# A change to a kernel

A Trainium2 kernel in raw Bass. Each change is traced through the code before it is run; then its result is given, and at the end why.

## The inputs

From the reference program:

~~~python
D_MODEL = 1024
BATCH = 1
SEQ = 256
DEPTH = 1
HEAD_DIM = 64
N_Q_HEADS = 8
N_KV_HEADS = 2
Q_PER_KV = N_Q_HEADS // N_KV_HEADS
ATTN_WIDTH = N_Q_HEADS * HEAD_DIM
KV_WIDTH = N_KV_HEADS * HEAD_DIM
WINDOW = 128
ATT_BLOCK = 128
CHUNK = 128
N_SG_GROUPS = 8
SG_GROUP_DIM = 64
SG_WIDTH = N_SG_GROUPS * SG_GROUP_DIM
SPLIT_SIZES = (ATTN_WIDTH, KV_WIDTH, KV_WIDTH, SG_WIDTH, SG_WIDTH, D_MODEL, D_MODEL)
IN_WIDTH = sum(SPLIT_SIZES)
SPLIT_POINTS = tuple(int(v) for v in np.cumsum(SPLIT_SIZES)[:-1])
N_EXPERTS = 32
TOP_K = 4
D_EXPERT = D_MODEL
SWIGLU_LIMIT = 7.0
SWIGLU_ALPHA = 1.702
MOE_BLOCK = 256
NORM_EPS = 1e-6
kernel_name = 'hybrid_gmlp_swa_sink_moe_block'
_drawn_inputs = setup_inputs
def setup_inputs(seed: int = 0) -> dict:
    key = jax.random.key(seed)
    ks = jax.random.split(key, 28)
    L, D, E, I = DEPTH, D_MODEL, N_EXPERTS, D_EXPERT
    nrm = lambda k, shape, s: jax.random.normal(k, shape, jnp.float32) * s
    gain = lambda k, shape: 1.0 + 0.05 * jax.random.normal(k, shape, jnp.float32)
    return {
        'x': nrm(ks[0], (BATCH, SEQ, D), 1.0),
        'c': nrm(ks[1], (BATCH, D), 1.0),
        'w_mod': nrm(ks[2], (L, D, 6 * D), D ** -0.5),
        'b_mod': nrm(ks[3], (L, 6 * D), 0.02),
        'g_pre_mix': gain(ks[4], (L, D)),
        'g_post_mix': gain(ks[5], (L, D)),
        'w_in': nrm(ks[6], (L, D, IN_WIDTH), D ** -0.5),
        'b_in': nrm(ks[7], (L, IN_WIDTH), 0.02),
        'attn_sinks': nrm(ks[8], (L, N_Q_HEADS), 0.5),
        'sg_ln_g': gain(ks[9], (L, SG_WIDTH)),
        'sg_ln_b': nrm(ks[10], (L, SG_WIDTH), 0.02),
        'sg_w': nrm(ks[11], (L, N_SG_GROUPS, CHUNK, CHUNK), CHUNK ** -0.5),
        'sg_b': gain(ks[12], (L, N_SG_GROUPS, CHUNK)),
        'w_br_attn': nrm(ks[13], (L, ATTN_WIDTH, D), ATTN_WIDTH ** -0.5),
        'w_br_sg': nrm(ks[14], (L, SG_WIDTH, D), SG_WIDTH ** -0.5),
        'w_out': nrm(ks[15], (L, D, D), D ** -0.5),
        'b_out': nrm(ks[16], (L, D), 0.02),
        'g_pre_ffn': gain(ks[17], (L, D)),
        'g_post_ffn': gain(ks[18], (L, D)),
        'w_router': nrm(ks[19], (L, D, E), D ** -0.5),
        'b_router': nrm(ks[20], (L, E), 0.01),
        'w_mlp1': nrm(ks[21], (L, E, D, 2 * I), D ** -0.5),
        'b_mlp1': nrm(ks[22], (L, E, 2 * I), 0.02),
        'w_mlp2': nrm(ks[23], (L, E, I, D), I ** -0.5),
        'b_mlp2': nrm(ks[24], (L, E, D), 0.02),
    }
def setup_inputs(seed=0):
    import zlib
    import numpy as np
    out = dict(_drawn_inputs(seed))
    spreads = {}
    factors = {'b_mlp1': 5.979, 'b_mlp2': 8.0}
    for name, (base, spread) in spreads.items():
        noise = np.random.default_rng([zlib.crc32(name.encode()), seed]).standard_normal(out[name].shape)
        drawn = base * np.exp(spread * noise) if base else spread * noise
        out[name] = __import__('jax').numpy.asarray(drawn.astype(out[name].dtype))
    for name, factor in factors.items():
        out[name] = (out[name] * factor).astype(out[name].dtype)
    return out
~~~

## The kernel

This version passes the check below. Parts that the changes do not touch are left out, as marked.

~~~python
from contextlib import ExitStack
import numpy as np
import concourse.bass as bass
import concourse.mybir as mybir
F32 = mybir.dt.float32
I32 = mybir.dt.int32
ACT = mybir.ActivationFunctionType
ALU = mybir.AluOpType
AX = mybir.AxisListType
P = 128
SEQ, D = 256, 1024
TT = SEQ // P
KT = D // P
HEADS, KV_HEADS, HD = 8, 2, 64
GROUPS, SGW = 8, 512
EXPERTS, TOP_K = 32, 4
BLK = 32
MAX_BLOCKS = SEQ // BLK
HALF = 512
NQ, QW = 4, D // 4
QUARTER = 32
ALPHA, LIMIT, EPS = 1.702, 7.0, 1e-6
SLOTS, PIECE = 6, KT * D
FRONT_SLOTS = 3
FAR = 1.0e30
MASKED = -1.0e30
UNROUTED = 10000.0
MOD_EARLY, IN_PIECES, MOD_LATE = [0, 1], [2, 3, 4, 5], [6, 7, 8, 9]
BR_PIECE, OUT_PIECE, FRONT_PIECES = 10, 11, 12
V_C, V_GPREMIX, V_BQ, V_BK, V_BU, V_BG, V_ROWS = 0, 8, 16, 20, 21, 25, 41
def layer_program(nc, t, out):
    ctx = ExitStack()
    with ctx:
        def sb(name, shape, dt=F32):
            return ctx.enter_context(nc.sbuf_tensor(name, shape, dt))
        def sem(name):
            return ctx.enter_context(nc.semaphore(name))
        W = sb("weight_slots", [P, SLOTS, KT, D])
        h2 = sb("h2", [P, TT, D])
        ident = sb("ident", [P, P])
        slot_iota = sb("slot_iota", [P, SEQ])
        b1q = sb("b1q", [P, HALF])
        posx = sb("posx", [P, TT, EXPERTS])
        gates = sb("gates", [P, TT, EXPERTS])
        order = sb("order", [P, EXPERTS], I32)
        nblk = sb("nblk", [P, EXPERTS], I32)
# ... lines 47 to 50 left out
        xg_rows, xgT, gbuf, sig, lbuf, actT, y_sb = (work_sb[:, i, :] for i in range(7))
        gm = sb("gm", [P, TT, P])
        mod_late = sb("mod_late", [P, 2, HALF])
        post_rows = sb("post_rows", [P, 2, HALF])
        small = sb("small", [P, 456])
        work_flat = work_sb[:].rearrange("p a b -> p (a b)")
# ... lines 57 to 64 stand in the diff
            n = int(np.prod(dims))
            a = front[:, place[0]:place[0] + n]
            place[0] += n
# ... lines 68 to 74 left out
        sg_rows = front[:, 4096:4096 + GROUPS * P].rearrange("p (g s) -> p g s", g=GROUPS)
# ... lines 76 to 81 left out
        at = place[0] - 2 * TT * D
        pT = front[:, at:at + 24 * P].rearrange("p (i q) -> p i q", i=24)
        at = place[0]
# ... lines 85 to 90 left out
        rows = front[:, at:at + 4 * D].rearrange("p (r n) -> p r n", r=4)
        L1 = fb(HEADS, 2 * P)
        at = place[0] - KT * SEQ
        mT = front[:, at:at + KT * SEQ].rearrange("p (k s) -> p k s", k=KT)
        mod_early = front[:, at:at + HALF]
# ... lines 96 to 102 left out
        modT = fb(16)
# ... lines 104 to 124 left out
        def scols(*dims):
            n = int(np.prod(dims))
            sm[0] += n
            assert sm[0] <= 456
            a = small[:, sm[0] - n:sm[0]]
# ... lines 130 to 141 stand in the diff
        big = banks[:, 4:8, :]
        bigf = big.rearrange("p b n -> p (b n)")
        mod_ps = banks[:, 3, :]
        bank_g, bank_l, bank_y, bank_x = (banks[:, b, 0:QW] for b in range(4))
        turned_g = bank_g
        y_ps = bigf.rearrange("p (t n) -> p t n", t=TT)
        sums = big.rearrange("p q (t n) -> p q t n", t=TT)
        park = nc.dram_tensor("parked", (P, (TT + 1) * D), F32).ap()
# ... lines 150 to 158 stand in the diff
        cact_ready, csig_ready = sem("cact_ready"), sem("csig_ready")
        k_swapped = sem("k_swapped")
        root_in, root_out = sem("root_in"), sem("root_out")
        mod_full, mod_ready = sem("mod_full"), sem("mod_ready")
        mod_evac, modT_full, late_in, lgT_full, lgT_ready = map(sem, (
            "mod_evac", "modT_full", "late_in", "lgT_full", "lgT_ready"))
        hT_dve, hT_act = sem("hT_dve"), sem("hT_act")
        z_full, z_evac = sem("z_full"), sem("z_evac")
        scores_full, logits_ready, probs_exp, probs_ready = map(sem, (
            "scores_full", "logits_ready", "probs_exp", "probs_ready"))
        negm_ready, sink_exp = sem("negm_ready"), sem("sink_exp")
        pT_full, pT_evac = sem("pT_full"), sem("pT_evac")
        att_full, att_evac = sem("att_full"), sem("att_evac")
        vsg_biased, vsg_gelu, vsg_ready, v_ready = map(sem, (
            "vsg_biased", "vsg_gelu", "vsg_ready", "v_ready"))
        mix_full, ysg_ready = sem("mix_full"), sem("ysg_ready")
        mod_rows_ready, rowb_full, rowb_evac = map(sem, (
            "mod_rows_ready", "rowb_full", "rowb_evac"))
        br_full, merged_ready = sem("br_full"), sem("merged_ready")
        y_full, y_biased, ysq_ready = sem("y_full"), sem("y_biased"), sem("ysq_ready")
        x1_ready, x1sq_ready, h2_ready = sem("x1_ready"), sem("x1sq_ready"), sem("h2_ready")
        h2T_full, h2T_evac = sem("h2T_full"), sem("h2T_evac")
        logits_full, lg_ready = sem("logits_full"), sem("lg_ready")
        negtop_ready, gexp_ready, chosen_ready = map(sem, (
# ... lines 183 to 189 stand in the diff
            sem, ("sel_ready", "gsel_ready", "bsel_ready", "pool_waits", "g_ready", "l_ready",
                  "gl_ready", "act_ready"))
        xg_evac, xgT_ready, gm_ready, sig_ready, actT_ready, res_ready = map(sem, (
            "xg_evac", "xgT_ready", "gm_ready", "sig_ready", "actT_ready", "res_ready"))
        gather_full, xturn_full, gm_full, g_full, l_full, aturn_full, res_full, combined = map(
            sem, ("gather_full", "xturn_full", "gm_full", "g_full", "l_full", "aturn_full",
                  "res_full", "combined"))
        reloaded, fsq_ready, out_ready, out_done = map(sem, (
# ... lines 198 to 200 left out
        w_mod, w_in = piece(t["w_mod"][0]), piece(t["w_in"][0])
# ... lines 202 to 218 left out
        def _(sp):
            for n in range(FRONT_PIECES):
                s = n % FRONT_SLOTS
                if n >= FRONT_SLOTS:
# ... lines 223 to 232 stand in the diff
                    sp.dma_start(W[:, s, :, 0:b - a], w_in[:, :, a:b]).then_inc(slot_full[s], 16)
                elif n in MOD_LATE:
                    a = (n - MOD_LATE[0] + 2) * D
                    sp.dma_start(W[:, s], w_mod[:, :, a:a + D]).then_inc(slot_full[s], 16)
                elif n == BR_PIECE:
                    sp.dma_start(W[:, s, 0:4], w_br_attn).then_inc(slot_full[s], 16)
                    sp.dma_start(W[:, s, 4:8], w_br_sg).then_inc(br_sg_full, 16)
                else:
                    sp.dma_start(W[:, s], w_out).then_inc(slot_full[s], 16)
            def load(e, half, value):
                s = 3 * half
                sp.wait_ge(g_full, value)
                sp.dma_start(W[:, s], w1[e, :, :, 0:D]).then_inc(slot_full[s], 16)
                sp.wait_ge(l_full, value)
                sp.dma_start(W[:, s + 1], w1[e, :, :, D:2 * D]).then_inc(slot_full[s + 1], 16)
# ... lines 248 to 286 left out
        def _(pool):
# ... lines 288 to 316 left out
            def turns(first, end):
                with pool.Fori(first, end) as i:
# ... lines 319 to 321 left out
                    with pool.Fori(0, n) as c:
# ... lines 323 to 345 left out
                        pool.sem_inc(pool_waits, 1)
                        g.tensor_copy(bsel[:], ident[:, bass.ds(4 * e, 4)].unsqueeze(2)
                                      .to_broadcast([P, 4, BLK])).then_inc(bsel_ready, 1)
                        pool.reg_add(blk, blk, 1)
            turns(0, 2)
            pool.wait_ge(order_ready, 1)
# ... lines 352 to 354 left out
            pool.wait_ge(gsel_ready, total)
            pool.sem_inc(pool_waits, 1)
            g.memset(sel[:], 0.0).then_inc(sel_ready, 1)
# ... lines 358 to 367 stand in the diff
                (V_BQ, 4, b_in[:, 0:512]), (V_BK, 1, b_in[:, 512:640]),
                (V_BU, 4, b_in[:, 768:1280]), (V_BG, 16, b_in[:, 1792:3840])]
            for r, n, v in vec_loads:
                act.dma_start(vec_rows[r:r + n, :], v.rearrange("a (r c) -> (a r) c", c=P)
# ... lines 372 to 381 stand in the diff
                act.dma_start(dst, src.to_broadcast([P, src.shape[1]])).then_inc(cols_in, 16)
            for half in range(2):
                act.dma_start(sg_bias[half * HD:(half + 1) * HD],
                              t["sg_b"].rearrange("l (j h) t -> (l h) j t", h=2)[half:half + 1]
                              .to_broadcast([HD, 4, P])).then_inc(cols_in, 16)
            act.dma_start(wr, t["w_router"][0].rearrange("(k p) e -> p k e", p=P)).then_inc(cols_in, 16)
# ... lines 388 to 399 stand in the diff
            s.activation(csig, vecT[:, V_C:V_C + KT], ACT.Sigmoid).then_inc(csig_ready, 1)
            for m in range(TT):
# ... lines 402 to 404 left out
            def root(n, dst):
                act.wait_ge(root_in, n + 1)
# ... lines 407 to 415 stand in the diff
                last = s.activation(hT[:, k, :], bigf[:, k * SEQ:(k + 1) * SEQ], ACT.Identity,
                                    bias=modT[:, k:k + 1], scale=A1[:, k:k + 1])
# ... lines 418 to 423 left out
            def z_tile(r, dst, width, func, bias):
                act.wait_ge(z_full, r + 1)
                src = banks[:, r % 3, 0:width]
                if bias is None:
                    s.copy(dst, src).then_inc(z_evac, 1)
                else:
                    s.activation(dst, src, func, bias=bias).then_inc(z_evac, 1)
            def gate_tile(j):
                z_tile(15 + j, gate_sig[:, j, :], SEQ, ACT.Sigmoid, vecT[:, V_BG + j:V_BG + j + 1])
            def exps(b, L):
                act.wait_ge(negm_ready, 2 * b + 1)
                for h in range(HEADS):
                    last = s.activation(L[:, h, :], L[:, h, :], ACT.Exp, scale=0.125,
                                        bias=negm[:, b, h:h + 1], accum_out=den[:, b, h:h + 1])
# ... lines 438 to 461 left out
            for r in range(3):
                act.wait_ge(pT_full, r + 1)
                b = 2 * (r % 2)
                s.copy(pT[:, 8 * r:8 * r + 8, :].rearrange("p i q -> p (i q)"),
                       bigf[:, b * 512:(b + 2) * 512]).then_inc(pT_evac, 1)
            act.wait_ge(att_full, 1)
            s.copy(yattT.rearrange("p j s -> p (j s)"), bigf[:, 1024:2048]).then_inc(att_evac, 1)
            for i in range(2):
# ... lines 470 to 476 stand in the diff
                             accum_out=sumsq_y[:, m:m + 1]).then_inc(ysq_ready, 1)
                root(2 + 2 * m, rstd_y[:, m:m + 1])
                act.wait_ge(x1_ready, m + 1)
                s.activation(sq_scratch[:, m, :], x_sb[:, m, :], ACT.Square,
                             accum_out=sumsq_x1[:, m:m + 1]).then_inc(x1sq_ready, 1)
# ... lines 482 to 492 stand in the diff
                   banks[0:EXPERTS, 3, 0:SEQ]).then_inc(gT_ready, 1)
            for done in (xg_evac, xgT_ready, sig_ready, actT_ready):
                act.sem_inc(done, 1)
            act.wait_ge(table_ready, 1)
            blk = act.alloc_register("act_block")
            act.reg_mov(blk, 1)
            def gathered(count, read):
                act.wait_ge(gather_full, count)
                act.wait_ge(xturn_full, read)
                s.copy(xg_rows, bank_x).then_inc(xg_evac, 1)
                act.wait_ge(xturn_full, count)
                act.wait_ge(l_full, read)
                s.copy(xgT, bank_y).then_inc(xgT_ready, 1)
            gathered(2, 1)
            def turns(first, end):
                with act.Fori(first, end) as i:
                    n = act.value_load(nblk[0:1, bass.ds(i, 1)], min_val=1, max_val=MAX_BLOCKS)
                    with act.Fori(0, n) as _c:
# ... lines 511 to 518 left out
                        s.copy(gm[:].rearrange("p t q -> p (t q)"), turned_g).then_inc(gm_ready, 1)
                        act.wait_ge(aturn_full, this)
                        act.wait_ge(res_full, prev)
                        s.copy(actT, bank_l).then_inc(actT_ready, 1)
                        act.wait_ge(res_full, this)
                        act.wait_ge(combined, this)
                        s.copy(y_sb, bank_y).then_inc(res_ready, 1)
                        act.reg_add(blk, blk, 1)
            turns(0, 2)
# ... lines 528 to 533 stand in the diff
                s.activation(fsq_scratch[:, m, :].rearrange("p (q n) -> p q n", q=NQ),
                             sums[:, :, m, :], ACT.Square,
# ... lines 536 to 538 left out
        def _(dve):
            v = nc.vector
            steps = [0]
            def link(ins):
                steps[0] += 1
                ins.then_inc(dve_step, 1)
                dve.wait_ge(dve_step, steps[0])
            roots = [0]
            def rstd_of(dst, sq, n):
                link(v.tensor_scalar(dst, sq, 1.0 / n, EPS, ALU.mult, ALU.add))
# ... lines 549 to 554 stand in the diff
            rstd_of(rstd, sumsq, D)
            for m in range(TT):
# ... lines 557 to 563 stand in the diff
                                   in1=vecT[:, V_GPREMIX:V_GPREMIX + KT],
                                   op0=ALU.add, op1=ALU.mult).then_inc(mod_ready, 1)
            dve.wait_ge(mod_ready, 2)
# ... lines 567 to 574 left out
            v.tensor_tensor(v_tok, v_tok, bias_v.unsqueeze(1).to_broadcast([P, TT, P]),
                            ALU.add).then_inc(v_ready, 1)
            def logits(b, L, src, dist_b):
# ... lines 578 to 586 left out
                v.tensor_scalar(negm[:, b, :], mx[:, b, :], -0.125, None,
                                ALU.mult).then_inc(negm_ready, 1)
                dve.wait_ge(negm_ready, 2 * b + 1)
                v.scalar_tensor_tensor(out=sinkp[:, b, :], in0=sink8, scalar=0.125,
                                       in1=negm[:, b, :], op0=ALU.mult,
                                       op1=ALU.add).then_inc(negm_ready, 1)
            def probs(b, L, width):
                dve.wait_ge(probs_exp, b + 1)
                dve.wait_ge(sink_exp, b + 1)
                link(v.tensor_tensor(den[:, b, :], den[:, b, :], sinkp[:, b, :], ALU.add))
# ... lines 597 to 603 stand in the diff
                v.tensor_tensor(v_sg[:, m, :], v_sg[:, m, :], bias_vsg,
                                ALU.add).then_inc(vsg_biased, 1)
            logits(1, L0, bigf[:, 0:1024].rearrange("p (h k) -> p h k", h=HEADS), dist[:, P:2 * P])
# ... lines 607 to 611 left out
            for m in range(TT):
                link(v.tensor_scalar(v_sg[:, m, :], v_sg[:, m, :], mv[:, m, 0:1],
                                     ln_rstd[:, m:m + 1], ALU.subtract, ALU.mult))
                link(v.tensor_tensor(v_sg[:, m, :], v_sg[:, m, :], ln_g, ALU.mult))
# ... lines 616 to 640 stand in the diff
                    dve.wait_ge(merged_ready, n)
                src = banks[:, n % 3, :]
                v.tensor_tensor(mT[:, n, :], src[:, 0:SEQ], gate_sig[:, n, :],
                                ALU.mult).then_inc(dve_step, 1)
                v.tensor_tensor(branch, src[:, SEQ:2 * SEQ], gate_sig[:, 8 + n, :],
                                ALU.mult).then_inc(dve_step, 1)
                steps[0] += 2
                dve.wait_ge(dve_step, steps[0])
                v.tensor_tensor(mT[:, n, :], mT[:, n, :], branch, ALU.add).then_inc(merged_ready, 1)
            dve.wait_ge(rowb_evac, 4)
            for m in range(TT):
                one = slice(m, m + 1)
                for h in range(2):
                    dve.wait_ge(y_full, 2 * m + h + 1)
                    c = slice(h * 512, (h + 1) * 512)
                    v.tensor_tensor(xn[:, m, c], y_ps[:, m, c], bias_out[:, c],
                                    ALU.add).then_inc(y_biased, 1)
# ... lines 658 to 662 left out
                v.tensor_tensor(x_sb[:, m, :], x_sb[:, m, :], xn[:, m, :],
                                ALU.add).then_inc(x1_ready, 1)
                dve.wait_ge(x1sq_ready, m + 1)
                rstd_of(rstd_x1[:, one], sumsq_x1[:, one], D)
                link(v.scalar_tensor_tensor(out=h2[:, m, :], in0=x_sb[:, m, :],
                                            scalar=rstd_x1[:, one], in1=rows[:, 1, :],
                                            op0=ALU.mult, op1=ALU.mult))
# ... lines 670 to 702 stand in the diff
            v.tensor_tensor(gates[:], gates[:], gsum.unsqueeze(2).to_broadcast(wide),
                            ALU.mult).then_inc(gates_ready, 1)
            dve.wait_ge(pos_full, 1)
            pos_ps = banks[:, 2, 0:3 * EXPERTS].rearrange("p (t e) -> p t e", t=3)
# ... lines 707 to 721 stand in the diff
                "p (a b) -> p a b", a=R)
# ... lines 723 to 733 stand in the diff
                link(v.tensor_tensor(grid, grid, values.unsqueeze(1).to_broadcast(square),
                                     ALU.mult))
# ... lines 736 to 747 stand in the diff
                with dve.Fori(first, end) as i:
                    n = dve.value_load(nblk[0:1, bass.ds(i, 1)], min_val=1, max_val=MAX_BLOCKS)
# ... lines 750 to 772 left out
            for m in range(TT):
# ... lines 774 to 777 left out
                v.tensor_tensor(y_out[:, m, :], y_out[:, m, :], x1_back[:, m, :],
                                ALU.add).then_inc(out_ready, 1)
        @block.tensor
        def _(pe):
            mm, tr = nc.tensor.matmul, nc.tensor.transpose
            def piece_in(n):
                pe.wait_ge(slot_full[n % FRONT_SLOTS], 16 * (n // FRONT_SLOTS + 1))
                return W[:, n % FRONT_SLOTS]
            pe.wait_ge(consts_ready, 1)
            pe.wait_ge(vecs_in, 16 * 6)
            tr(banks[:, 0, 0:V_ROWS], vec_rows[0:V_ROWS, :],
# ... lines 789 to 800 stand in the diff
            modulation(0, MOD_EARLY[0])
            pe.wait_ge(xn_ready, TT)
            for k in range(KT):
# ... lines 804 to 808 left out
            pe.wait_ge(mod_evac, 1)
# ... lines 810 to 812 left out
            pe.wait_ge(sgw_in, 16)
# ... lines 814 to 823 left out
            def z_transposed(r, w, cols):
                b = z_bank(r)
                for k in range(KT):
                    last = mm(b[:, 0:SEQ], w[:, k, cols], hT[:, k, :], start=(k == 0),
                              stop=(k == KT - 1))
                last.then_inc(z_full, 1)
# ... lines 830 to 835 stand in the diff
                for k in range(KT):
                    last = mm(b[:, m * P:(m + 1) * P], hT[:, k, m * P:(m + 1) * P],
                              w[:, k, 640:768], start=(k == 0), stop=(k == KT - 1))
# ... lines 839 to 841 left out
            def scores(b, width):
# ... lines 843 to 845 left out
                for h in range(HEADS):
                    part = slice((h % 2) * HD, (h % 2 + 1) * HD)
                    keys = kT if h % 2 == h // 4 else kT_swapped
                    at = ((h % 2) * 4 + h // 2) * width
# ... lines 850 to 890 left out
            for h in range(HEADS):
                vh = slice((h // 4) * HD, (h // 4 + 1) * HD)
                rows_h = slice((h % 2) * HD, (h % 2 + 1) * HD)
                at = 1024 + (h // 2) * SEQ
# ... lines 895 to 901 left out
            for g in range(GROUPS):
                rows_g = slice((g % 2) * HD, (g % 2 + 1) * HD)
                for m in range(TT):
                    at = (g // 2) * SEQ + m * P
                    last = mm(bigf[rows_g, at:at + P], v_sg[:, m, g * HD:(g + 1) * HD], wT[:, g, :],
                              start=True, stop=True)
# ... lines 908 to 930 stand in the diff
                                  w[:, 4 * side + k, n * P:(n + 1) * P], src[:, k, :],
                                  start=(k == 0), stop=(k == 3))
                last.then_inc(br_full, 1)
            w = piece_in(OUT_PIECE)
            pe.wait_ge(merged_ready, KT)
            pe.wait_ge(rowb_evac, 4)
# ... lines 937 to 961 left out
            pe.wait_ge(chosen_ready, 1)
            pe.wait_ge(consts_ready, 5)
# ... lines 964 to 970 left out
            pe.wait_ge(gates_ready, 1)
            for m in range(TT):
# ... lines 973 to 983 stand in the diff
            pe.wait_ge(table_ready, 1)
            blk = pe.alloc_register("pe_block")
# ... lines 986 to 1004 left out
            def layer(bank, w, turned, bias_row, full):
# ... lines 1006 to 1009 left out
                for k in range(KT):
                    at = (k % 2) * P + (k // 2) * BLK
# ... lines 1012 to 1015 left out
            def expert_block(base, full):
# ... lines 1017 to 1042 left out
                pe.wait_ge(xgT_ready, following)
                pe.wait_ge(slot_full[base + 2], full)
                layer(bank_y, W[:, base + 2], actT, None, res_full)
# ... lines 1046 to 1053 stand in the diff
                                      max_val=MAX_BLOCKS)
                    first = FRONT_PIECES // FRONT_SLOTS + 1 if half == 0 else 1
                    full = pe.snap(16 * i + 16 * first)
# ... lines 1057 to 1059 left out
            pe.wait_ge(order_ready, 1)
# ... lines 1061 to 1063 left out
            pe.wait_ge(gm_ready, total)
            pe.wait_ge(res_ready, total)
# ... lines 1066 to 1082 left out
~~~

## The check

Each version is built for the chip and then run in the instruction-level simulator with its race detector on. The run must end, and the outputs must be finite and agree with the reference within bounds. A version can fail by a data race, a semaphore race, a deadlock, NaN or inf, wrong values, a read of memory that it has not written, or a refusal by the build. The simulator fills memory that was never written with NaN and refuses most reads of bytes that still belong to an earlier tile.

## Change 1, to the kernel above

~~~diff
--- before.py
+++ after.py
@@ -57,8 +57,8 @@
         U, ones = work_flat[:, 0:P], work_flat[:, P:2 * P]
         gT = work_flat[0:EXPERTS, 256:512].rearrange("p (t q) -> p t q", t=TT)
         lgT = work_flat[0:EXPERTS, 256:512]
-        wr = work_flat[:, 512:768].rearrange("p (k e) -> p k e", k=KT)
-        b2_sb = work_flat[0:EXPERTS, 768:1792]
+        b2_sb = work_flat[0:EXPERTS, 512:1536]
+        wr = work_flat[:, 1536:1792].rearrange("p (k e) -> p k e", k=KT)
         front = W[:, FRONT_SLOTS:SLOTS, :, :].rearrange("p s k n -> p (s k n)")
         place = [0]
         def fb(*dims):
@@ -130,12 +130,12 @@
             return a if len(dims) == 1 else a.rearrange("p (a b) -> p a b", a=dims[0])
         bias_router = scols(EXPERTS)
         revidx = scols(EXPERTS)
-        lg = scols(TT, EXPERTS)
-        picked = scols(TT, EXPERTS)
+        padded = scols(TT, EXPERTS + TOP_K)
+        largest = scols(TT, 2 * TOP_K)
         chosen = scols(TT, EXPERTS)
-        work = scols(TT, EXPERTS)
-        top, negtop, rank, gsum = scols(TT), scols(TT), scols(TT), scols(TT)
-        blocks_f = scols(EXPERTS)
+        negtop, gsum = scols(TT), scols(TT)
+        blocks_f, ends = scols(EXPERTS), scols(MAX_BLOCKS - 1)
+        warm = scols(1)
         key, place_f, flip = scols(EXPERTS - 2), scols(EXPERTS - 2), scols(EXPERTS - 2)
         sumsq_f, rstd_f = scols(TT), scols(TT)
         banks = ctx.enter_context(nc.psum_tensor("banks", [P, 8, 512], F32))
@@ -150,9 +150,11 @@
         slot_full = [sem(f"slot_full_{s}") for s in range(SLOTS)]
         br_sg_full = sem("br_sg_full")
         distance_ready = sem("distance_ready")
-        early_issued, rest_issued = sem("early_issued"), sem("rest_issued")
+        early_issued, rest_may_go = sem("early_issued"), sem("rest_may_go")
+        in_rest_full = sem("in_rest_full")
         x_in, vecs_in, bmod_in, sgw_in, cols_in = map(sem, (
             "x_in", "vecs_in", "bmod_in", "sgw_in", "cols_in"))
+        warm_ready = sem("warm_ready")
         consts_ready, masked_w = sem("consts_ready"), sem("masked_w")
         dve_step, act_step, pool_step = sem("dve_step"), sem("act_step"), sem("pool_step")
         sq_ready, xn_ready, xnT_full = sem("sq_ready"), sem("xn_ready"), sem("xnT_full")
@@ -183,7 +185,6 @@
             "negtop_ready", "gexp_ready", "chosen_ready"))
         pos_full, gates_ready, gT_full, gT_ready = map(sem, (
             "pos_full", "gates_ready", "gT_full", "gT_ready"))
-        b2_used = sem("b2_used")
         order_ready = sem("order_ready")
         table_ready, front_done, parked = sem("table_ready"), sem("front_done"), sem("parked")
         sel_ready, gsel_ready, bsel_ready, pool_waits, g_ready, l_ready, gl_ready, act_ready = map(
@@ -223,10 +224,14 @@
                     sp.wait_ge(*piece_done[n - FRONT_SLOTS])
                 if n == 1:
                     sp.wait_ge(early_issued, 1)
-                if n == 2:
-                    sp.wait_ge(rest_issued, 1)
                 if n in MOD_EARLY:
                     sp.dma_start(W[:, s], w_mod[:, :, n * D:(n + 1) * D]).then_inc(slot_full[s], 16)
+                elif n == IN_PIECES[0]:
+                    for h in range(2):
+                        sp.dma_start(W[:, s, :, h * HALF:(h + 1) * HALF],
+                                     w_in[:, :, h * HALF:(h + 1) * HALF]
+                                     ).then_inc((slot_full[s], in_rest_full)[h], 16)
+                    sp.sem_inc(rest_may_go, 1)
                 elif n in IN_PIECES:
                     a = (n - IN_PIECES[0]) * D
                     b = min(a + D, IN_W)
@@ -358,10 +363,9 @@
         @block.scalar
         def _(act):
             s = nc.scalar
-            def spread_rows(dst, src, done):
-                act.dma_start(dst[0:src.shape[0] // HALF * QUARTER],
-                              src.rearrange("(r n) -> r n", n=HALF).unsqueeze(1).to_broadcast(
-                                  [src.shape[0] // HALF, QUARTER, HALF])).then_inc(done, 16)
+            def spread_vector(dst, src, done):
+                act.dma_start(dst, src.rearrange("(q n) -> q n", n=QW).unsqueeze(1).to_broadcast(
+                    [NQ, QUARTER, QW])).then_inc(done, 16)
             b_in = t["b_in"]
             vec_loads = [
                 (V_C, 8, t["c"]), (V_GPREMIX, 8, t["g_pre_mix"]),
@@ -372,10 +376,12 @@
                               ).then_inc(vecs_in, 16)
             for m in range(TT):
                 act.dma_start(x_sb[:, m, :], x_dram[:, m, :]).then_inc(x_in, 16)
-            b_mod, row4 = t["b_mod"][0], 4 * HALF
-            spread_rows(mod_early, b_mod[0:row4], bmod_in)
+            b_mod = t["b_mod"][0]
+            for i in range(2):
+                spread_vector(mod_early[:, i * QW:(i + 1) * QW], b_mod[i * D:(i + 1) * D], bmod_in)
+            act.dma_start(sg_rows, t["sg_w"].rearrange("l g t s -> t (l g) s")).then_inc(sgw_in, 16)
             act.sem_inc(early_issued, 1)
-            act.dma_start(sg_rows, t["sg_w"].rearrange("l g t s -> t (l g) s")).then_inc(sgw_in, 16)
+            act.wait_ge(rest_may_go, 1)
             for dst, src in ((bias_v, b_in[:, 640:768]), (bias_vsg, b_in[:, 1280:1792]),
                              (ln_g, t["sg_ln_g"]), (ln_b, t["sg_ln_b"]), (bias_out, t["b_out"]),
                              (bias_router, t["b_router"]), (sink8, t["attn_sinks"])):
@@ -388,12 +394,13 @@
             act.dma_start(b2_sb, t["b_mlp2"][0]).then_inc(cols_in, 16)
             act.dma_start(b1q[:], t["b_mlp1"].rearrange("l e (n c) -> (l e n) c", c=HALF)
                           ).then_inc(cols_in, 16)
-            spread_rows(mod_late[:, 0, :], b_mod[row4:2 * row4], late_in)
-            spread_rows(mod_late[:, 1, :], b_mod[2 * row4:3 * row4], late_in)
-            spread_rows(post_rows[:, 0, :], t["g_post_mix"][0], late_in)
-            spread_rows(post_rows[0:2 * QUARTER, 1, :], t["g_pre_ffn"][0], late_in)
-            spread_rows(post_rows[2 * QUARTER:P, 1, :], t["g_post_ffn"][0], late_in)
-            act.sem_inc(rest_issued, 1)
+            for i in range(4):
+                spread_vector(mod_late[:, i // 2, (i % 2) * QW:(i % 2 + 1) * QW],
+                              b_mod[D * (i + 2):D * (i + 3)], late_in)
+            spread_vector(post_rows[:, 0, 0:QW], t["g_post_mix"][0], late_in)
+            spread_vector(post_rows[:, 1, 0:QW], t["g_pre_ffn"][0], late_in)
+            spread_vector(post_rows[:, 1, QW:2 * QW], t["g_post_ffn"][0], late_in)
+            act.wait_ge(warm_ready, 1)
             act.wait_ge(z_full, 1)
             s.copy(vecT[:, 0:V_ROWS], banks[:, 0, 0:V_ROWS]).then_inc(z_evac, 1)
             act.wait_ge(z_evac, 1)
@@ -407,9 +414,11 @@
                 s.activation(dst, dst, ACT.Sqrt).then_inc(root_out, 1)
             root(0, rstd)
             act.wait_ge(modT_full, 1)
-            s.copy(modT.rearrange("p (r j) -> p r j", r=4),
-                   mod_ps.rearrange("p (j r q) -> p r j q", j=4, r=4)[:, :, :, 0]
-                   ).then_inc(mod_ready, 1)
+            for i in range(2):
+                last = s.copy(modT[:, KT * i:KT * (i + 1)].rearrange("p (q j) -> p j q", j=2),
+                              mod_ps[:, QW * i:QW * (i + 1)].rearrange(
+                                  "p (j q n) -> p j q n", j=2, q=NQ)[:, :, :, 0])
+            last.then_inc(mod_ready, 1)
             act.wait_ge(xnT_full, 1)
             act.wait_ge(mod_ready, 2)
             for k in range(KT // 2, KT):
@@ -470,7 +479,8 @@
                 act.wait_ge(rowb_full, i + 1)
                 act.wait_ge(ysg_ready, 1)
                 for j, r in enumerate(((0, 2), (1, 3))[i]):
-                    s.copy(rows[:, r, :], bigf[:, j * D:(j + 1) * D]).then_inc(rowb_evac, 1)
+                    s.copy(rows[:, r, :].rearrange("p (q n) -> p q n", q=NQ),
+                           big[:, :, j * QW:(j + 1) * QW]).then_inc(rowb_evac, 1)
             for m in range(TT):
                 act.wait_ge(y_biased, 2 * m + 2)
                 s.activation(sq_scratch[:, m, :], xn[:, m, :], ACT.Square,
@@ -482,11 +492,12 @@
                 root(3 + 2 * m, rstd_x1[:, m:m + 1])
             act.wait_ge(h2T_full, 1)
             s.copy(hT.rearrange("p k s -> p (k s)"), bigf).then_inc(h2T_evac, 1)
+            s.activation(warm, warm, ACT.Exp).then_inc(act_step, 1)
             act.wait_ge(lgT_full, 1)
             s.copy(lgT, banks[0:EXPERTS, 0, 0:SEQ]).then_inc(lgT_ready, 1)
             act.wait_ge(negtop_ready, 1)
             for m in range(TT):
-                last = s.activation(gates[:, m, :], lg[:, m, :], ACT.Exp, bias=negtop[:, m:m + 1])
+                last = s.activation(gates[:, m, :], padded[:, m, 0:EXPERTS], ACT.Exp, bias=negtop[:, m:m + 1])
             last.then_inc(gexp_ready, 1)
             act.wait_ge(gT_full, 1)
             s.copy(gT.rearrange("p t q -> p (t q)"),
@@ -528,6 +539,8 @@
             act.wait_ge(order_ready, 1)
             turns(2, EXPERTS)
             total = act.snap(blk)
+            act.wait_ge(act_step, 1)
+            s.activation(warm, warm, ACT.Sqrt)
             act.wait_ge(combined, total + 1)
             act.wait_ge(reloaded, 16)
             for m in range(TT):
@@ -549,6 +562,8 @@
                 v.reciprocal(dst, dst).then_inc(root_in, 1)
                 roots[0] += 1
                 dve.wait_ge(root_out, roots[0])
+            v.memset(padded, FAR)
+            v.memset(warm, 1.0).then_inc(warm_ready, 1)
             dve.wait_ge(csig_ready, 1)
             v.tensor_tensor(cact, vecT[:, V_C:V_C + KT], csig, ALU.mult).then_inc(cact_ready, 1)
             dve.wait_ge(sq_ready, TT)
@@ -557,7 +572,7 @@
                 v.tensor_scalar(xn[:, m, :], x_sb[:, m, :], rstd[:, m:m + 1], None,
                                 ALU.mult).then_inc(xn_ready, 1)
             dve.wait_ge(mod_full, 2)
-            dve.wait_ge(bmod_in, 16)
+            dve.wait_ge(bmod_in, 16 * 2)
             v.tensor_tensor(mod_early, mod_early, mod_ps, ALU.add).then_inc(mod_evac, 1)
             dve.wait_ge(mod_ready, 1)
             v.scalar_tensor_tensor(out=A1, in0=modT[:, 8:16], scalar=1.0,
@@ -597,7 +612,8 @@
                 link(v.reciprocal(den[:, b, :], den[:, b, :]))
                 v.tensor_tensor(L, L, den[:, b, :].unsqueeze(2).to_broadcast([P, HEADS, width]),
                                 ALU.mult).then_inc(probs_ready, 1)
-            dve.wait_ge(consts_ready, 2)
+            dve.wait_ge(consts_ready, 4)
+            v.tensor_scalar(ends, slot_iota[:, 1:MAX_BLOCKS], float(BLK), 0.5, ALU.mult, ALU.add)
             logits(0, L1, bigf.rearrange("p (h k) -> p h k", h=HEADS), dist)
             dve.wait_ge(z_evac, 15)
             for m in range(TT):
@@ -616,25 +632,24 @@
                 v.tensor_tensor(v_sg[:, m, :], v_sg[:, m, :], ln_b, ALU.add).then_inc(vsg_ready, 1)
             probs(0, L1, 2 * P)
             probs(1, L0, P)
+            dve.wait_ge(late_in, 16 * 7)
+            dve.wait_ge(mod_full, 4)
+            link(v.tensor_tensor(mod_late[:, 0, :], mod_late[:, 0, :], mod_ps, ALU.add))
+            dve.sem_inc(mod_evac, 1)
+            v.tensor_tensor(mod_late[:, 0, 0:QW], mod_late[:, 0, 0:QW], post_rows[:, 0, 0:QW],
+                            ALU.mult).then_inc(mod_rows_ready, 1)
             dve.wait_ge(mix_full, 1)
             link(v.tensor_tensor(
                 ysgT.rearrange("p j (b q) -> p j b q", b=2),
                 bigf[:, 0:1024].rearrange("p (j b q) -> p j b q", j=4, b=2),
                 sg_bias.unsqueeze(2).to_broadcast([P, 4, 2, P]), ALU.add))
             v.tensor_tensor(ysgT, ysgT, uT, ALU.mult).then_inc(ysg_ready, 1)
-            dve.wait_ge(late_in, 16 * 5)
-            lo, hi = slice(0, P // 2), slice(P // 2, P)
-            dve.wait_ge(mod_full, 4)
-            link(v.tensor_tensor(mod_late[:, 0, :], mod_late[:, 0, :], mod_ps, ALU.add))
-            dve.sem_inc(mod_evac, 1)
-            v.tensor_tensor(mod_late[lo, 0, :], mod_late[lo, 0, :], post_rows[lo, 0, :],
-                            ALU.mult).then_inc(mod_rows_ready, 1)
             dve.wait_ge(mod_full, 6)
             link(v.tensor_tensor(mod_late[:, 1, :], mod_late[:, 1, :], mod_ps, ALU.add))
-            v.scalar_tensor_tensor(out=mod_late[lo, 1, :], in0=mod_late[lo, 1, :], scalar=1.0,
-                                   in1=post_rows[lo, 1, :], op0=ALU.add, op1=ALU.mult)
-            v.tensor_tensor(mod_late[hi, 1, :], mod_late[hi, 1, :], post_rows[hi, 1, :],
-                            ALU.mult).then_inc(mod_rows_ready, 1)
+            v.scalar_tensor_tensor(out=mod_late[:, 1, 0:QW], in0=mod_late[:, 1, 0:QW], scalar=1.0,
+                                   in1=post_rows[:, 1, 0:QW], op0=ALU.add, op1=ALU.mult)
+            v.tensor_tensor(mod_late[:, 1, QW:2 * QW], mod_late[:, 1, QW:2 * QW],
+                            post_rows[:, 1, QW:2 * QW], ALU.mult).then_inc(mod_rows_ready, 1)
             for n in range(KT):
                 dve.wait_ge(br_full, n + 1)
                 if n:
@@ -670,33 +685,25 @@
                 v.tensor_tensor(h2[:, m, :], h2[:, m, :], rows[:, 2, :],
                                 ALU.add).then_inc(h2_ready, 1)
             dve.wait_ge(logits_full, 1)
+            lg = padded[:, :, 0:EXPERTS]
             v.tensor_tensor(lg, banks[:, 1, 0:TT * EXPERTS].rearrange("p (t e) -> p t e", t=TT),
                             bias_router.unsqueeze(1).to_broadcast([P, TT, EXPERTS]),
                             ALU.add).then_inc(lg_ready, 1)
             dve.wait_ge(lg_ready, 1)
             dve.sem_inc(front_done, 1)
-            link(v.tensor_copy(work, lg))
             wide = [P, TT, EXPERTS]
-            for r in range(TOP_K):
-                link(v.tensor_reduce(top, work, AX.X, ALU.max))
-                if r == 0:
-                    v.tensor_scalar(negtop, top, -1.0, None, ALU.mult).then_inc(negtop_ready, 1)
-                link(v.tensor_tensor(picked, work, top.unsqueeze(2).to_broadcast(wide),
-                                     ALU.is_equal))
-                link(v.tensor_tensor(picked, picked, revidx.unsqueeze(1).to_broadcast(wide),
-                                     ALU.mult))
-                link(v.tensor_reduce(rank, picked, AX.X, ALU.max))
-                link(v.tensor_tensor(picked, revidx.unsqueeze(1).to_broadcast(wide),
-                                     rank.unsqueeze(2).to_broadcast(wide), ALU.is_equal))
-                if r == 0:
-                    link(v.tensor_copy(chosen, picked))
-                else:
-                    link(v.tensor_tensor(chosen, chosen, picked, ALU.add))
-                if r < TOP_K - 1:
-                    link(v.scalar_tensor_tensor(out=work, in0=picked, scalar=MASKED, in1=work,
-                                                op0=ALU.mult, op1=ALU.add))
-            dve.sem_inc(chosen_ready, 1)
+            for m in range(TT):
+                last = v.max(largest[:, m, :], padded[:, m, :])
+            link(last)
+            v.tensor_scalar(negtop, largest[:, :, TOP_K], -1.0, None, ALU.mult).then_inc(negtop_ready, 1)
             dve.wait_ge(gexp_ready, 1)
+            for m in range(TT):
+                last = v.match_replace(padded[:, m, :], largest[:, m, :], padded[:, m, :], MASKED)
+            link(last)
+            v.tensor_scalar(chosen, lg, MASKED, None, ALU.is_equal).then_inc(chosen_ready, 1)
+            dve.wait_ge(chosen_ready, 1)
+            v.memset(y_sb, 0.0).then_inc(res_ready, 1)
+            v.memset(gm[:], 0.0).then_inc(gm_ready, 1)
             link(v.tensor_tensor(gates[:], gates[:], chosen, ALU.mult))
             link(v.tensor_reduce(gsum, gates[:], AX.X, ALU.add))
             link(v.reciprocal(gsum, gsum))
@@ -707,15 +714,17 @@
             link(v.tensor_scalar(posx[:], pos_ps[:, 0:TT, :], UNROUTED, None, ALU.add))
             link(v.scalar_tensor_tensor(out=posx[:], in0=chosen, scalar=-UNROUTED, in1=posx[:],
                                         op0=ALU.mult, op1=ALU.add))
-            link(v.tensor_scalar(blocks_f, pos_ps[:, 2, :], BLK + 0.5, 1.0, ALU.is_gt, ALU.add))
-            for j in range(2, MAX_BLOCKS):
-                link(v.scalar_tensor_tensor(out=blocks_f, in0=pos_ps[:, 2, :],
-                                            scalar=BLK * j + 0.5, in1=blocks_f,
-                                            op0=ALU.is_gt, op1=ALU.add))
+            full_blocks = post_rows[:].rearrange("p i n -> p (i n)")[:, 0:EXPERTS * (MAX_BLOCKS - 1)
+                                                                     ].rearrange("p (e j) -> p e j", e=EXPERTS)
+            over = [P, EXPERTS, MAX_BLOCKS - 1]
+            link(v.tensor_tensor(full_blocks, pos_ps[:, 2, :].unsqueeze(2).to_broadcast(over),
+                                 ends.unsqueeze(1).to_broadcast(over), ALU.is_gt))
+            link(v.tensor_reduce(blocks_f, full_blocks, AX.X, ALU.add))
+            link(v.tensor_scalar(blocks_f, blocks_f, 1.0, None, ALU.add))
+            v.tensor_copy(nblk[:, 0:2], blocks_f[:, 0:2])
+            v.tensor_copy(order[:, 0:2], slot_iota[:, 0:2]).then_inc(table_ready, 1)
             link(v.scalar_tensor_tensor(out=key, in0=pos_ps[:, 2, 2:EXPERTS], scalar=float(EXPERTS),
                                         in1=revidx[:, 2:EXPERTS], op0=ALU.mult, op1=ALU.add))
-            v.tensor_copy(nblk[:, 0:2], blocks_f[:, 0:2])
-            v.tensor_copy(order[:, 0:2], slot_iota[:, 0:2]).then_inc(table_ready, 1)
             R = EXPERTS - 2
             square = [P, R, R]
             grid = post_rows[:].rearrange("p i n -> p (i n)")[:, 0:R * R].rearrange(
@@ -723,11 +732,12 @@
             link(v.tensor_tensor(grid, key.unsqueeze(1).to_broadcast(square),
                                  key.unsqueeze(2).to_broadcast(square), ALU.is_gt))
             link(v.tensor_reduce(place_f, grid, AX.X, ALU.add))
-            link(v.tensor_scalar(flip, place_f, -4.0, 2.0 * R - 1.0, ALU.mult, ALU.add))
-            link(v.scalar_tensor_tensor(out=flip, in0=place_f, scalar=R / 2 - 0.5, in1=flip,
+            link(v.tensor_scalar(flip, place_f, -4.0, 2.0 * R - 5.0, ALU.mult, ALU.add))
+            link(v.scalar_tensor_tensor(out=flip, in0=place_f, scalar=R / 2 - 1.5, in1=flip,
                                         op0=ALU.is_gt, op1=ALU.mult))
             link(v.scalar_tensor_tensor(out=place_f, in0=place_f, scalar=2.0, in1=flip,
                                         op0=ALU.mult, op1=ALU.add))
+            link(v.tensor_scalar(place_f, place_f, 2.0, 0.0, ALU.add, ALU.max))
             for table, values in ((order, slot_iota[:, 2:EXPERTS]), (nblk, blocks_f[:, 2:EXPERTS])):
                 link(v.tensor_tensor(grid, slot_iota[:, 0:R].unsqueeze(2).to_broadcast(square),
                                      place_f.unsqueeze(1).to_broadcast(square), ALU.is_equal))
@@ -736,12 +746,8 @@
                 link(v.tensor_reduce(key, grid, AX.X, ALU.add))
                 link(v.tensor_copy(table[:, 2:EXPERTS], key))
             dve.sem_inc(order_ready, 1)
-            dve.wait_ge(b2_used, 1)
-            v.memset(y_sb, 0.0).then_inc(res_ready, 1)
-            v.memset(gm[:], 0.0).then_inc(gm_ready, 1)
             for done in (g_ready, l_ready, gl_ready, act_ready):
                 dve.sem_inc(done, 1)
-            dve.wait_ge(table_ready, 1)
             blk = dve.alloc_register("dve_block")
             dve.reg_mov(blk, 1)
             def turns(first, end):
@@ -789,12 +795,12 @@
                ident[0:V_ROWS, 0:V_ROWS]).then_inc(z_full, 1)
             def modulation(i, n):
                 w = piece_in(n)
+                at = (i % 2) * QW
                 for k in range(KT):
-                    for h in range(2):
-                        at = (2 * (i % 2) + h) * QUARTER
-                        last = mm(mod_ps[at:at + QUARTER, :],
+                    for q in range(NQ):
+                        last = mm(mod_ps[q * QUARTER:(q + 1) * QUARTER, at:at + QW],
                                   cact[:, k:k + 1].to_broadcast([P, QUARTER]),
-                                  w[:, k, h * HALF:(h + 1) * HALF], start=(k == 0),
+                                  w[:, k, q * QW:(q + 1) * QW], start=(k == 0),
                                   stop=(k == KT - 1))
                 last.then_inc(mod_full, 1)
             pe.wait_ge(cact_ready, 1)
@@ -830,6 +836,7 @@
             w = piece_in(IN_PIECES[0])
             for j in range(4):
                 z_transposed(3 + j, w, slice(j * P, (j + 1) * P))
+            pe.wait_ge(in_rest_full, 16)
             z_transposed(7, w, slice(512, 640))
             b = z_bank(8)
             for m in range(TT):
@@ -908,23 +915,25 @@
             last.then_inc(mix_full, 1)
             pe.wait_ge(mod_evac, 2)
             modulation(4, MOD_LATE[2])
-            modulation(5, MOD_LATE[3])
+            def spread_over_partitions(i):
+                pe.wait_ge(mod_rows_ready, i + 1)
+                for q in range(NQ):
+                    row = slice(q * QUARTER, q * QUARTER + 1)
+                    last = mm(big[:, q, :], ones[row, :], mod_late[row, i, :], start=True, stop=True)
+                last.then_inc(rowb_full, 1)
             pe.wait_ge(att_evac, 1)
             pe.wait_ge(ysg_ready, 1)
-            for i in range(2):
-                pe.wait_ge(mod_rows_ready, i + 1)
-                if i:
-                    pe.wait_ge(rowb_evac, 2)
-                for r in range(4):
-                    q = slice(r * QUARTER, r * QUARTER + 1)
-                    last = mm(big[:, r, :], ones[q, :], mod_late[q, i, :], start=True, stop=True)
-                last.then_inc(rowb_full, 1)
+            spread_over_partitions(0)
+            modulation(5, MOD_LATE[3])
             w = piece_in(BR_PIECE)
             pe.wait_ge(br_sg_full, 16)
             pe.wait_ge(z_evac, 31)
             for n in range(KT):
                 if n >= 3:
                     pe.wait_ge(merged_ready, n - 2)
+                if n == 2:
+                    pe.wait_ge(rowb_evac, 2)
+                    spread_over_partitions(1)
                 for side, src in ((0, yattT), (1, ysgT)):
                     for k in range(4):
                         last = mm(banks[:, n % 3, side * SEQ:(side + 1) * SEQ],
@@ -973,11 +982,12 @@
                 last = tr(banks[0:E, 3, m * P:(m + 1) * P], gates[:, m, :], ident[:])
             last.then_inc(gT_full, 1)
             pe.wait_ge(gT_ready, 1)
-            for q in range(NQ):
-                for m in range(TT):
-                    last = mm(sums[:, q, m, :], gT[:, m, :], b2_sb[:, q * QW:(q + 1) * QW],
-                              start=(m == 0), stop=False, skip_group_check=True)
-            last.then_inc(b2_used, 1)
+            def open_sums(quarters):
+                for q in quarters:
+                    for m in range(TT):
+                        mm(sums[:, q, m, :], gT[:, m, :], b2_sb[:, q * QW:(q + 1) * QW],
+                           start=(m == 0), stop=False, skip_group_check=True)
+            open_sums((0, 1))
             for done in (xturn_full, gm_full, g_full, l_full, aturn_full, res_full, combined,
                          gather_full):
                 pe.sem_inc(done, 1)
@@ -1046,8 +1056,10 @@
                 pe.reg_add(blk, blk, 1)
             pe.wait_ge(sel_ready, 2)
             gather()
+            open_sums((2,))
             pe.wait_ge(xg_evac, 2)
             turn(bank_y, xg_rows, xturn_full)
+            open_sums((3,))
             def turns(i):
                 for half in range(2):
                     n = pe.value_load(nblk[0:1, bass.ds(2 * i + half, 1)], min_val=1,
~~~

### Trace

1. The diff, in order.
 - `b2_sb` moves to work_flat 512:1536 and `wr` to 1536:1792.
 - `small` gains padded, largest, ends and warm; it loses lg, picked, work, top and rank.
 - Semaphores: `rest_may_go`, `in_rest_full` and `warm_ready` are new; `rest_issued` and `b2_used` are gone.
 - SP splits piece 2 into two DMAs and then increments rest_may_go.
 - ACT uses `spread_vector`: bmod_in counts 2 DMAs, late_in counts 7. There are new waits, a new modT copy and a new rows copy.
 - ACT adds `warm` Exp and Sqrt and reads padded for gates.
 - DVE adds memsets of padded and warm, `ends`, and the late modulation before mix_full. Top-4 uses max and match_replace. The memsets of y_sb and gm come earlier. Block counts and the order table change.
 - PE changes the modulation layout in bank 3, waits on in_rest_full, adds `spread_over_partitions`, and splits the sums opening into `open_sums((0, 1))`, `((2,))` and `((3,))`.

2. Start-up. Can SP and ACT wait on each other? SP at n=1 waits early_issued, which ACT raises after the b_mod and sg_w DMAs without waiting on SP. SP then issues pieces 1 and 2, neither of which needs a freed slot, and raises rest_may_go. ACT goes on. DVE raises warm_ready before its first wait. No cycle.

3. Piece 2. Columns 0:512 go to slot_full[2], 512:1024 to in_rest_full. PE runs z tiles 3 to 6 on columns 0:512, then waits `in_rest_full, 16` before columns 512:640. The later 640:768 matmuls follow that wait. Each semaphore gets one 16 for this piece, and the slot's next piece waits on piece_done. Closed.

4. Modulation. Index i=0 writes columns 0:256 of bank 3 in quadrants q=0..3; i=1 writes 256:512. The start flag at i=1 clears written bits of the bank quadrant. The Trainium skill's PSUM page says bits are cleared and data kept, and the i=0 group is complete by then. Group q stays in its own quadrant. Transposing 128-column chunk j of half i gives mod[i*1024 + q*256 + j*128 + p] at column 32q, so k = 2q+j, which the `"p (q j) -> p j q"` view stores. bmod_in waits 32 and late_in 112, for 2 and 4+3 DMAs. These agree.

5. Rows. mod_late[:, 0] holds vectors 2 and 3, mod_late[:, 1] holds 4 and 5; the copies take r=(0,2), then (1,3). DVE raises mod_rows_ready to 1 after mod_full 4, before mix_full. PE spreads 0 after ysg_ready, then runs modulation(5), which lifts mod_full to 6. DVE then raises mod_rows_ready to 2. PE runs n=0 and 1; at n=2 it waits rowb_evac 2, which ACT gives after rowb_full 1. n=3 needs merged_ready 1, available from DVE. No deadlock, and the second spread cannot overwrite banks 4-7 before the first is copied.

6. `small` space: the removed names take 296 columns (lg, picked, chosen, work 64 each, 8 for four pairs, 32 for blocks_f). The new ones take 72+16+64+4+32+7+1 = 196. The assert of 456 is safe.

7. Top-4. padded row m holds 32 logits and four FAR. `v.max` gives eight values: four FAR, then the top four logits, so largest[:, :, 4] is the maximum. match_replace turns all eight into MASKED, and `chosen` marks four logits. ACT reads padded for Exp; DVE waits gexp_ready before replacing. The FAR columns are written by the first DVE memset, with many completed links in between. Closed, equal logits aside, where the values are drawn randomly.

8. Block counts. ends = 32.5, 64.5, ..., 224.5, seven values; the sum plus 1 is the former count. 32*7 = 224 columns fit post_rows. Is slot_iota ready at consts_ready 4? The Pool lines that raise it are left out.

9. Order table, R=30. For p=0 place is 2; p=13 gives 28. For p=14: 28-1+2 = 29. p=15: 30-5+2 = 27. p=28: 56-57+2 = 1. p=29: 58-61+2 = -1, clamped to 0. All of 0..29 appear once. Closed.

10. The early y_sb memset. The copies `s.copy(xgT, bank_y)` and similar are 256 columns wide, since bank_y is `banks[:, b, 0:QW]`. Seven such buffers fill the 1792 columns of work_flat, so y_sb is 1536:1792, the new `wr`. The router matmuls that read wr end before logits_full, which DVE waited on. b2_sb covers gbuf, sig, lbuf and actT, so the memset misses it. gm is a tensor of its own. Closed, and this is why b2_used could go.

11. The split opening. What do open_sums((2,)) and ((3,)) read after the gather? They read `gT` and b2_sb. b2_sb's overlays are written after g_full or l_full counts of the first expert block, issued later on PE. gT is `work_flat[0:EXPERTS, 256:512]`, and xgT is work_sb index 1, also columns 256:512. ones and U in 0:256 are not read here.

12. Who writes xgT first? ACT runs `gathered(2, 1)`: `wait_ge(gather_full, 2)`, `wait_ge(xturn_full, 1)`, copy into xg_rows with xg_evac to 2; then `wait_ge(xturn_full, 2)`, `wait_ge(l_full, 1)`, `s.copy(xgT, bank_y)`. PE primes gather_full, xturn_full and l_full to 1 by `pe.sem_inc(done, 1)`, right after open_sums((0, 1)). gather() brings gather_full to 2. open_sums((2,)) comes next, before `turn(bank_y, xg_rows, xturn_full)`; the Trainium skill's TensorE page states that matmuls complete in program order, so xturn_full 2 implies q=2 is finished. That trip is safe.

13. For q=3, PE issues `turn(...)`, whose increment makes xturn_full 2, and only then `open_sums((3,))`: two matmuls reading gT[:, 0, :] and gT[:, 1, :]. ACT's last waits are xturn_full 2 and l_full 1. Both are met once the turn completes, with nothing later from PE required. ACT then writes partitions 0:128 of columns 256:512, gT's 32 partitions included, while the matmuls may still read them. Could table_ready, order_ready or another wait hold ACT back? table_ready was passed before gathered; order_ready is waited on only after turns(0, 2). xgT_ready, raised by the copy, is waited on by PE in expert_block, the reverse direction. Nothing orders the q=3 reads before the ACT write. The old code issued all four quarters before priming the counters.

14. Remaining places: `warm` Exp increments act_step and the later Sqrt waits for 1; other uses of act_step are not printed. The Sqrt result is unused. Bank 7 is written by open_sums((3,)) while ACT reads bank_y, bank 6, so there is no bank clash there if the list `bank_g, bank_l, bank_y, bank_x` lies outside the sums, as those sums stay open throughout.

15. Step 14 needs correcting on the bank: big is banks 4:8 and must stay accumulating, so bank_y lies in banks 0 to 3; the conclusion of no clash stands.

16. Weighing: front-end ordering, routing and permutation hold. The one fault is the unordered read of gT by open_sums((3,)) against ACT's write of xgT. It exists in every schedule as a missing order, and a race detector should report it before wrong values in quarter 3 could be compared. The forecast is a data race in SBUF.

Verdict before the run: it fails with a data race (chance of passing: 5 in 100).

### Result

The version failed with a data race.

~~~text
PsumBankConflict: PSUM bank conflict (core 0): PE WRITE(banks) and the earlier DVE READ(banks) both use PSUM bank 2, partitions 0-31, and nothing orders them: the earlier instruction is DVE instruction #132 and engine PE is only synchronized with DVE instructions through #131.
Prior Instruction I-984 : DVE TensorScalarPtr out=[dt.float32@small_set+260:[[456, 128], [1, 30]]] in=[dt.float32@banks_set+1090:[[4096, 128], [1, 30]], 32, dt.float32@small_set+34:[[456, 128], [1, 30]]] op0=AluOpType.mult reverse0=False op1=AluOpType.add reverse1=False apply_transpose=False is_tensor_scalar_addr=False is_scalar_tensor_tensor=True is_tensor_tensor_scan=False negate_second_output=False  update:S[dve_step]++1
Current Instruction I-1903 :  PE Matmult wait:S[xg_evac]>=2 out=[dt.float32@banks_set+1024:[[4096, 128], [1, 128]]] in=[dt.float32@ident_set:[[128, 128], [1, 128]], dt.float32@work_sb_set:[[1792, 128], [1, 128]]] start_tensor_calc=True stop_tensor_calc=True is_transpose=True tile_size=(128, 128) tile_position=(0, 0) 
~~~

## Trying a fix

The message's earlier access is DVE #132, reading 30 floats from `banks` offset 1090 = 1024 + 2*32 + 2 with scalar 32: the `key` line, in bank 2. The current one is PE's transpose of `work_sb` into offset 1024, waiting `xg_evac` 2: `turn(bank_y, xg_rows, xturn_full)`. The change moved `key` behind the `order` copy that raises `table_ready`, likely #131, so PE's `table_ready` wait no longer covers it. Bank conflicts go by bank, so different columns do not help. `key` must precede that increment; a new semaphore would do too, but restoring the order needs no count. The same slip, a use left behind its signal, stands in step 13: `open_sums((3,))` reads `gT` after the turn whose increment lets ACT overwrite it through `xgT`. It must precede that turn.

~~~diff
--- before.py
+++ after.py
@@ -722,8 +722,8 @@
             link(v.tensor_reduce(blocks_f, full_blocks, AX.X, ALU.add))
             link(v.tensor_scalar(blocks_f, blocks_f, 1.0, None, ALU.add))
+            link(v.scalar_tensor_tensor(out=key, in0=pos_ps[:, 2, 2:EXPERTS], scalar=float(EXPERTS),
+                                        in1=revidx[:, 2:EXPERTS], op0=ALU.mult, op1=ALU.add))
             v.tensor_copy(nblk[:, 0:2], blocks_f[:, 0:2])
             v.tensor_copy(order[:, 0:2], slot_iota[:, 0:2]).then_inc(table_ready, 1)
-            link(v.scalar_tensor_tensor(out=key, in0=pos_ps[:, 2, 2:EXPERTS], scalar=float(EXPERTS),
-                                        in1=revidx[:, 2:EXPERTS], op0=ALU.mult, op1=ALU.add))
             R = EXPERTS - 2
             square = [P, R, R]
@@ -1059,6 +1059,6 @@
             open_sums((2,))
             pe.wait_ge(xg_evac, 2)
+            open_sums((3,))
             turn(bank_y, xg_rows, xturn_full)
-            open_sums((3,))
             def turns(i):
                 for half in range(2):
~~~

`table_ready` now follows every DVE read of `pos_ps`, so PE's transpose into bank 2 is ordered. The quarter 3 matmuls now precede the turn that raises `xturn_full` to 2, so ACT's write of `xgT` follows their reads of `gT`. No count, wait or space total changes, and the opening stays split into three calls. The remaining risk is a later fault in left-out lines, which the early stop hid; it weighs moderately. Chance of passing: 85 in 100.

The patched version passed the check.

The run confirms the two edits together; neither was tested alone, and the patched version was not run on a chip. Restoring `key` before `table_ready` cures the reported fault at the price of one DVE step before that signal. The second edit closes step 13's missing order, but gives up running quarter 3's matmuls beside ACT's `xgT` copy. "different columns do not help" is no part of this case: in bank 2 the read covers columns 66 to 95 and the transpose writes columns 0 to 127, so the write could also replace values that `key` has yet to read.

## Why change 1 failed

The deciding rule is the message's: two engines on one bank and quadrant need an order. The Trainium skill's PSUM page agrees: simultaneous access raises PSUM_COLLISION and readers mostly get wrong data. Before the change, `key` was linked ahead of both copies, so one signal covered the last `pos_ps` read. A chip is exposed, since nothing orders the two; the gather and ACT's copy into `xg_rows` come between `table_ready` and the transpose, so `key` likely finishes first (not run).

The trace in hindsight. Wrong cause: the trace blamed the `gT` read in SBUF, while the run reported a PSUM bank. Step 9 checked only the permutation of `place_f`, not what `table_ready` now covers.

False steps: 14, "bank_y, bank 6": it is bank 2; step 15 moved it to "banks 0 to 3" without naming it. 16, "The one fault": the bank 2 conflict is another, and PE issues the reported write before `open_sums((3,))`. 6, "The removed names": `chosen`, `negtop`, `gsum` and `blocks_f` stay and are counted on both sides; the assert is still safe.

Step 13's missing order holds in the printed code, but no run reported it. The patched version closes it along with the bank conflict, so its pass does not show whether the check would have reported it. The body of `turn` is left out; that it raises `xturn_full` is read from its arguments. Steps 8, 10 and 11 also rested partly on left-out lines.

To carry over. When a diff moves a semaphore increment earlier on an engine, list each access that now follows it. Check whether an engine that the increment releases, directly or through further waits, later touches the same PSUM bank and quadrant, or the same SBUF bytes where either access is a write, with no other order between the two. Resolve aliases such as `bank_y` to their index.
